# A change to a kernel

A Trainium2 kernel in raw Bass. Each change is traced through the code before it is run; then its result is given, and at the end why.

## The inputs

From the reference program:

~~~python
D_MODEL = 1024
BATCH = 1
SEQ = 512
DEPTH = 2
N_MEM = 256
RMS_EPS = 1e-6
N_SUBNORMS = 6
ML_HEADS = 4
ML_QK_DIM = D_MODEL // 2 // ML_HEADS
ML_V_DIM = D_MODEL // ML_HEADS
ML_CHUNK = 64
ML_GATE_CAP = 15.0
ML_IN_WIDTH = 2 * ML_HEADS * ML_QK_DIM + 2 * D_MODEL + 2 * ML_HEADS
SB_HEADS = 16
SB_HEAD_DIM = D_MODEL // SB_HEADS
SB_BLOCK = 128
XA_HEADS = 4
XA_HEAD_DIM = D_MODEL // XA_HEADS
D_FF = -(-8 * D_MODEL // (3 * 256)) * 256
N_ML_LAYERS = (DEPTH + 1) // 2
N_SB_LAYERS = DEPTH // 2
DEPTH_2 = 1
N_META = 16
HGRN_HEAD_V = 128
HGRN_WIDTH = D_MODEL // 2
HGRN_HEADS = HGRN_WIDTH // HGRN_HEAD_V
HGRN_EXPAND = 128
HGRN_KDIM = HGRN_HEADS * HGRN_EXPAND
CHUNK = 64
POOL_WINDOWS = (2, 4, 8, 16)
POOL_GROUPS = len(POOL_WINDOWS)
POOL_WIDTH = D_MODEL // 2
POOL_GROUP_DIM = POOL_WIDTH // POOL_GROUPS
D_FF_2 = 2816
CONV_WIDTH = 3
EPS = 1e-6
LOG_FLOOR = 1e-30
SPLITS = (HGRN_KDIM, HGRN_KDIM, HGRN_WIDTH, HGRN_WIDTH, POOL_WIDTH, D_MODEL, D_MODEL)
def setup_inputs(seed=0):
    out = dict(first_inputs(seed))
    for name, value in second_inputs(seed + 1).items():
        if name != "x":
            out[name + "_2"] = value
    return out
def setup_inputs(seed=0):
    import zlib
    import numpy as np
    out = dict(_drawn_inputs(seed))
    spreads = {}
    factors = {'ml_head_gain': 2.762,
     'meta_tokens_2': 2.862,
     'mix_norm_post_2': 3.044,
     'hgrn_out_norm_2': 5.481,
     'pool_scale_2': 4.024,
     'ffn_norm_post_2': 3.34,
     'ffn_conv_b_2': 8.0}
    for name, (base, spread) in spreads.items():
        noise = np.random.default_rng([zlib.crc32(name.encode()), seed]).standard_normal(out[name].shape)
        drawn = base * np.exp(spread * noise) if base else spread * noise
        out[name] = __import__('jax').numpy.asarray(drawn.astype(out[name].dtype))
    for name, factor in factors.items():
        out[name] = (out[name] * factor).astype(out[name].dtype)
    return out
~~~

## The kernel

This version passes the check below. Parts that the changes do not touch are left out, as marked.

~~~python
from contextlib import ExitStack
import numpy as np
import concourse.bass as bass
from concourse import mybir
from concourse.alu_op_type import AluOpType as ALU
F32 = mybir.dt.float32
F32R = mybir.dt.float32r
I32 = mybir.dt.int32
ACT = mybir.ActivationFunctionType
AX = mybir.AxisListType
P = 128
D = 1024
DT = D // P
S = 512
# ... lines 15 to 23 left out
SB_H, SB_D = 16, 64
XA_H, XA_D = 4, 256
# ... lines 26 to 28 left out
UT = 8
RING = 6
LAND = 6
# ... lines 32 to 51 left out
class Signal:
    def __init__(self, sem):
        self.sem, self.n = sem, 0
    def up(self, by=1):
        self.n += by
        return self.sem, by
    def now(self):
        return self.sem, self.n
    def at(self, n):
        return self.sem, n
# ... lines 62 to 64 left out
        self.at = -(-nc.sbuf_base // 64) * 64
    def place(self, name, shape, dt=F32, over=None):
        size = 4 * int(np.prod(shape[1:]))
        at = self.at if over is None else over
# ... lines 69 to 112 left out
SB_PS_PART = ((0, 768), (1024, 1536))
# ... lines 114 to 124 left out
    at, before = 0, []
# ... lines 126 to 137 left out
def build(nc, units, xT, memT, vecs_d, gates_w, gates_b, pool_w, conv_d, consts_d, masks_d, out):
    assert units.shape[0] == UNITS
    ctx = ExitStack()
    with ctx:
# ... lines 142 to 144 left out
        sem = lambda name: Signal(ctx.enter_context(nc.semaphore(name)))
# ... lines 146 to 175 left out
        ps = ctx.enter_context(nc.psum_tensor("ps", [P, 8, 512], F32))
# ... lines 177 to 239 left out
        split_rows = sb("sb_split", [P, 3, N], F32R, over=split_at)
        split_hi = [split_rows[:, n, 0:S] for n in range(3)] + [halves(f"sb_split{n}", 21504 + n * S, S) for n in range(5)]
# ... lines 242 to 248 left out
        STACKS_BEFORE = {0: 18, 1: 18, 3: 27, 4: 36, 5: 45, 6: 54, 7: 63}
# ... lines 250 to 252 left out
        scores = lambda h, part: flat[:, 3 * 512 * h + SB_PS_PART[part][0]:3 * 512 * h + SB_PS_PART[part][1]]
# ... lines 254 to 276 left out
        low = vecs[:, len(VEC) * DT + 4 * HALF_VEC["lower"]:len(VEC) * DT + 4 * HALF_VEC["lower"] + 4]
# ... lines 278 to 281 left out
        landed = [sem(f"unit_landed{j}") for j in range(LAND)]
        unit_hi, unit_lo, unit_done = sem("unit_hi"), sem("unit_lo"), sem("unit_multiplied")
        x_loaded = [sem(f"x_loaded{n}") for n in range(DT // 2)]
        vecs_loaded, consts_loaded, gates_loaded, mem_loaded, mix_loaded, stored = (
            sem(n) for n in ("vecs_loaded", "consts_loaded", "gates_loaded", "mem_loaded", "mix_loaded", "out_stored"))
        full = [sem(f"bank{b}_full") for b in range(8)]
        emptied = [sem(f"bank{b}_emptied") for b in range(8)]
        act_own, dve_own, pool_own = sem("act_own"), sem("dve_own"), sem("pool_own")
        eps_set = sem("eps_set")
        x_new, u_hi_at, u_lo_at, x_sq, x_sum, rstd_at = (sem(n) for n in ("x_new", "u_hi", "u_lo", "x_squared", "x_summed", "rstd"))
        y_sum, rstd_y_at, y_sq = sem("y_summed"), sem("rstd_y"), sem("y_squared")
        tail_gain, tail_rstd, tail_scaled, tail_x = (sem(n) for n in ("tail_y_gained", "tail_rstd", "tail_y_scaled", "tail_x"))
        mem_hi_at, mem_lo_at, mem_sq_at, mem_sum_at, rstd_m_at = (sem(n) for n in ("mem_hi", "mem_lo", "mem_squared", "mem_summed", "rstd_mem"))
        o_hi_at, o_lo_at = sem("mixed_hi"), sem("mixed_lo")
        ml_gate_v, ml_gate_s, ml_gw_hi, ml_gw_lo = (sem(n) for n in ("ml_gate_dve", "ml_gate_act", "ml_gw_hi", "ml_gw_lo"))
        ml_og_at, ml_arg, ml_exp, ml_sq, ml_r, ml_scaled = (
            sem(n) for n in ("ml_og", "ml_args", "ml_decays", "ml_num_squared", "ml_h_rstd", "ml_h_scaled"))
# ... lines 299 to 306 stand in the diff
            sem(n) for n in ("hg_qk", "hg_i", "hg_args", "hg_exp_k", "hg_exp_q", "hg_keys", "hg_queries", "hg_scores", "hg_i_tok",
                             "hg_k_tok", "hg_state", "hg_ends", "hg_o", "hg_o_squared", "hg_rstd", "hg_normed"))
        sg_at, z_at, b_hi_at, b_lo_at, gate_scaled = (sem(n) for n in ("sg", "z", "branch_hi", "branch_lo", "gate_scaled"))
        holder = {}
        ready_at, emptied_at, emptied_by, banks_at = {}, {}, {}, {}
        def holds(name, banks, ready):
            s = emptied[banks[0]]
            s.n += 1
            ready_at[name], emptied_at[name], emptied_by[name], banks_at[name] = ready, (s.sem, s.n), (s.sem, 1), banks
# ... lines 316 to 340 left out
        def tensor_engine():
# ... lines 342 to 350 left out
            def tile(u, q, k, rhs, parts, banks, first, last, at=0):
                await_weights(u, q // (UT // 2))
                hi = w_hi[:, u % RING, q * P:(q + 1) * P]
                lo = w_lo[:, u % LAND, q * P:(q + 1) * P]
                for h, (w, which) in enumerate(((hi, 0), (hi, 1), (lo, 0))):
# ... lines 356 to 406 left out
            def half_head(n, name, banks_of, abreast, part_of=None):
# ... lines 408 to 413 left out
                def half_tile(o, h, k):
                    part, bank, at = place(o, h)
                    if k == 0 and (h == 0 or at == 0):
                        await_empty([bank])
                    return tile(UNIT[name] + o, k, k, u_rhs, [part], [bank], k == 0, k == UT - 1, at)
                for h in range(2):
                    side_by_side = all_ if h else early
                    for k in range(UT):
                        pe.wait_ge(*u_lo_at.at(step(n, k, h)))
                        for o in range(side_by_side):
                            behind = 2 if o == side_by_side - 1 else 0
                            for kk in range(max(k - behind, 0), k - behind + 1) if k < UT - 1 else range(k - behind, UT):
                                ins = half_tile(o, h, kk)
                            if h and k == UT - 1:
# ... lines 428 to 431 left out
                    if h == 0:
                        for o in range(early, all_):
                            for k in range(UT):
# ... lines 435 to 438 left out
            def head(n, name, banks_of, abreast, part_of=None):
# ... lines 440 to 442 left out
                for k in range(UT):
# ... lines 444 to 488 left out
            def mlstm():
# ... lines 490 to 521 left out
                def scores(h):
                    B0 = 3 * (h % 2)
                    await_empty([B0, B0 + 1, B0 + 2])
                    for b in range(4):
                        a0 = 512 * B0 + AT[b]
                        ins = pe.matmul(flat[:, a0:a0 + S - b * P], ml_kT[:, h, b * P:(b + 1) * P], ml_qT[:, h, b * P:S],
                                        start=b != 3, stop=b != 1, skip_group_check=True)
                    ins.then_inc(*full[B0].up())
                    holds(("ml_s", h), [B0, B0 + 1, B0 + 2], full[B0].now())
# ... lines 531 to 578 left out
            def attend_memory(l):
# ... lines 580 to 599 left out
                def scores(h):
                    B0 = 2
                    pe.wait_ge(*xa_q_lo_at.at(8 * l + 2 * h + 2))
                    pe.wait_ge(*xa_kv_lo_at.at(8 * l + 4))
                    await_empty([B0, B0 + 1])
                    for b in range(4):
                        at = 0
                        for n in range(2):
                            o, cols = 2 * h + n, slice(b * P, (b + 1) * P)
                            for q_, k_ in ((xa_q_hi, xa_k_hi), (xa_q_hi, xa_k_lo), (xa_q_lo, xa_k_hi)):
                                ins = pe.matmul(ps[:, B0 + b // 2, (b % 2) * MEM:(b % 2 + 1) * MEM], q_[:, o, cols], k_[:, o, :],
                                                start=at == 0, stop=at == 5)
                                at += 1
                    ins.then_inc(*full[B0].up())
                    holds(("xa_s", l, h), [B0, B0 + 1], full[B0].now())
# ... lines 615 to 622 left out
                def times_v(h):
                    pe.wait_ge(*xa_kv_lo_at.at(8 * l + 8))
                    for n in range(2):
                        pe.wait_ge(*emptied_at["xa_pT", l, h, n])
                    for n in range(2):
                        await_empty([6 + n])
                        at, cols = 0, slice(h * XA_D + n * P, h * XA_D + (n + 1) * P)
                        for b in range(2):
                            for v_, p_ in ((xa_v_hi, pT_hi), (xa_v_hi, pT_lo), (xa_v_lo, pT_hi)):
                                ins = pe.matmul(ps[:, 6 + n, :], v_[:, b, cols], p_[:, 2 * (h % 2) + b, :], start=at == 0, stop=at == 5)
                                at += 1
                        ins.then_inc(*full[6 + n].up())
                        holds(("xa_o", l, h, n), [6 + n], full[6 + n].now())
# ... lines 636 to 638 left out
                def attended(o, k0, k1):
                    if k0 == 0:
                        await_empty(four(o))
                    for k in range(k0, k1):
                        if o == 0 or k == k0:
                            pe.wait_ge(*emptied_at["xa_o", l, k // 2, k % 2])
                        ins = tile(UNIT[f"xa_o{l}"] + o, k, k, xo_rhs, ONE, four(o), k == 0, k == UT - 1)
                    if k1 == UT:
# ... lines 647 to 649 left out
                scores(0)
                queries(3, 4)
                turned(0)
                scores(1)
                queries(5)
                times_v(0)
                turned(1)
                scores(2)
                queries(6)
                times_v(1)
                turned(2)
                queries(7)
                times_v(2)
                scores(3)
# ... lines 664 to 667 left out
                times_v(3)
# ... lines 669 to 692 left out
            def stick_breaking():
# ... lines 694 to 699 left out
                def z(h, i):
                    if i == UNSTACKED:
                        R, q_hi, k_hi = slice(64 * h, 64 * h + 64), u_hi[:, 4, XS], u_lo[:, 4, XS]
                        products = ((k_hi, q_hi), (k_hi, q_tile(i)), (k_tile(i), q_hi))
                        if h == 0:
                            pe.wait_ge(*sb_split.at(SPLITS_BEFORE[i]))
                    else:
                        qh0, k0, qh1, ql1 = STACKED[i]
                        R, k_ = slice(0, P), (k0, k_tile(i))[h]
                        products = ((k_, (qh0, qh1)[h]), (k_, (q_tile(i), ql1)[h]))
                        if h == 0:
                            pe.wait_ge(*sb_stacked.at(16 * STACKS_BEFORE[i]))
                    for n, blocks in enumerate(((3, 1, 2), (0,))):
                        if i:
                            pe.wait_ge(*(sb_a0, sb_a)[n].at(2 * (i - 1) + h + 1))
                        for b in blocks:
                            for at, (k_, q_) in enumerate(products):
                                pe.matmul(block(h, b), k_[R, b * P:(b + 1) * P], q_[R, b * P:S],
                                          start=b != 1 and at == 0, stop=False, skip_group_check=True)
                        for b in ((1, 2), (0,))[n]:
                            cols = 2 * P if b == 1 else P
                            at = 3 * 512 * h + SB_PS[3 if b == 1 else b]
                            ins = pe.matmul(flat[:, at:at + cols], ident_r, sb_fill[:, 0:cols], start=False, stop=False, skip_group_check=True)
                        ins.then_inc(*full[3 * h].up())
                        ready_at["sb_z", 2 * i + h, n] = full[3 * h].now()
                def sums(h, i):
                    at = 2 * i + h
                    pe.wait_ge(*sb_lo_at.at(2 * at + 1))
                    for b in (3, 2, 1, 0):
                        for j in range(3, b, -1):
                            for part in (sp_hi, sp_lo):
                                pe.matmul(block(h, b, (j - b) * P), neg_ones, part[:, h, SB_AT[j]:SB_AT[j] + S - j * P],
                                          start=False, stop=False, skip_group_check=True)
                        if b == 0:
                            pe.wait_ge(*sb_lo_at.at(2 * at + 2))
                        for part in (sp_hi, sp_lo):
                            ins = pe.matmul(block(h, b), neg_suffix, part[:, h, SB_AT[b]:SB_AT[b] + S - b * P],
                                            start=False, stop=part is sp_lo, skip_group_check=True)
                        if b < 2:
                            ins.then_inc(*full[3 * h + 1].up())
                            ready_at["sb_sums", at, 1 - b] = full[3 * h + 1].now()
                def mixed(o, k0, k1):
                    await_empty(four(o))
                    for k in range(k0, k1):
                        pe.wait_ge(*o_lo_at.at(8 + k + 1))
                        ins = tile(UNIT["sb_out"] + o, k, k, u_rhs, ONE, four(o), k == 0, k == UT - 1)
                    if k1 == UT:
                        ins.then_inc(*unit_done.up())
                        holds(("sb_out", o), four(o), unit_done.at(UNIT["sb_out"] + o + 1))
                def times_v(i):
                    pe.wait_ge(*sb_a.at(2 * i + 2))
                    if i >= 2:
                        pe.wait_ge(*o_lo_at.at(8 + i - 1))
                    for b in range(4):
                        for h in range(2):
                            ins = pe.matmul(ps[64 * h:64 * h + 64, 6 + i % 2, b * P:S], sb_v[:, b, i * P + 64 * h:i * P + 64 * h + 64],
                                            aT_of(h, i)[:, SB_AT[b]:SB_AT[b] + S - b * P], start=b == 0, stop=b == 3, skip_group_check=True)
                    ins.then_inc(*full[6 + i % 2].up())
                    ready_at["sb_av", i] = full[6 + i % 2].now()
                def first_scores():
                    await_empty([0, 1, 2])
                    pe.wait_ge(*sb_c.at(1))
                    z(0, 0)
                def second_scores():
                    sums(0, 0)
                    await_empty([3, 4, 5])
                    z(1, 0)
# ... lines 767 to 793 stand in the diff
                for at in range(filled[0], min(filled[0] + count, FILLERS * 6 * UT)):
                    o, half, k, n = at // (6 * UT), at // (3 * UT) % 2, at // 3 % UT, at % 3
                    u, bank, (c0, c1) = UNIT["mix_in"] + FIRST_FILLER + o, 6 + half, TWO[half]
                    if k == 0 and n == 0:
                        await_empty([bank])
                        if half == 0:
                            await_weights(u, 1)
                    w, r = ((w_hi[:, u % RING], u_hi), (w_hi[:, u % RING], u_lo), (w_lo[:, u % LAND], u_hi))[n]
                    ins = pe.matmul(ps[:, bank, 0:c1 - c0], w[:, k * P:(k + 1) * P], r[:, k, c0:c1],
                                    start=k == 0 and n == 0, stop=k == UT - 1 and n == 2)
                    if k == UT - 1 and n == 2:
# ... lines 805 to 876 left out
            def mix():
# ... lines 878 to 883 left out
                fill(FILLERS * 6 * UT)
# ... lines 885 to 900 left out
                output("mix_out", 0, SQUARE, u_rhs, GATE_PARTS, eight(0), {k: o_lo_at.at(16 + k + 1) for k in range(UT)})
# ... lines 902 to 914 left out
        def scalar_engine():
            table = act.preload_act_table_set
# ... lines 917 to 923 left out
            def rsqrt_mean(name, parts, width, dst, raised, last=None):
                for b, (c0, c1) in enumerate(parts):
                    act.wait_ge(*ready_at[name, b])
                    act.activation(dst[:, c0:c1], ps[:, banks_at[name, b][0], 0:c1 - c0], ACT.Ln, bias=eps[:, 0:1],
                                   scale=1.0 / width).then_inc(*emptied_by[name, b])
# ... lines 929 to 931 left out
                act.activation(dst[:, a:z] if last is None else last, dst[:, a:z], ACT.Exp, scale=-0.5).then_inc(*raised.up())
# ... lines 933 to 935 left out
            def upper_step(n, k, h=0):
# ... lines 937 to 942 left out
                act.activation(u_hi[:, k, a:z], x[:, k, a:z], ACT.Copy, scale=col(gain, k)).then_inc(*u_hi_at.up())
# ... lines 944 to 952 left out
            def out_and_norm(p, name, outs, y, y_parts, following, steps=None):
# ... lines 954 to 974 left out
                if not following:
# ... lines 976 to 983 left out
                    act.activation(rstd_y[:, c0:c1], rstd_y[:, c0:c1], ACT.Exp, scale=-0.5).then_inc(*tail_rstd.up())
# ... lines 985 to 1034 left out
            def tokens(name, b, g, v_tok):
                act.wait_ge(*ready_at[name, g, b])
                act.activation(v_tok[:, b, g * 4 * P:(g + 1) * 4 * P], ps[:, banks_at[name, g, b][0], :], ACT.Copy,
                               scale=rT[:, b:b + 1]).then_inc(*emptied_by[name, g, b])
            def mlstm():
# ... lines 1040 to 1078 left out
                def decays(h):
                    act.wait_ge(*ml_arg.at(h + 1))
                    act.activation(ml_w[:, h % 2, :], ml_w[:, h % 2, :], ACT.Exp, scale=-1.0).then_inc(*ml_exp.up())
                for j in range(8):
                    hi_to(UNIT["ml_v"] + j + LEAD + 1)
                    if j == 0:
                        act.wait_ge(*ml_gate_v.at(4))
                        act.activation(w1, lf, ACT.Abs).then_inc(*ml_gate_s.up())
                        act.wait_ge(*ml_gate_s.now())
                        act.activation(w1, w1, ACT.Exp, scale=-1.0).then_inc(*ml_gate_s.up())
                    if j == 1:
                        act.wait_ge(*ml_gate_s.now())
                        act.activation(w1, w1, ACT.Ln, bias=1.0).then_inc(*ml_gate_s.up())
                    if j == 4:
                        act.wait_ge(*ml_gate_v.at(9))
                        act.activation(floor_rows, w2, ACT.Exp, scale=-1.0).then_inc(*ml_gate_s.up())
                    if j == 6:
                        for h in range(ML_H):
                            act.wait_ge(*ready_at["ml_bc", h, 1])
                            act.activation(floor_bc[:, h, :], ps[:, banks_at["ml_bc", h, 1][0], :], ACT.Square, scale=EPS ** 0.5).then_inc(*emptied_by["ml_bc", h, 1])
# ... lines 1099 to 1107 left out
                def denominator_square(h):
# ... lines 1109 to 1112 left out
                    act.activation(d, ps[:, 3 * (h % 2), :], ACT.Square, scale=EPS ** 0.5).then_inc(*emptied_by["ml_den", h])
# ... lines 1114 to 1118 left out
                def rstd_head(h):
                    d = den[h % 2]
                    act.wait_ge(*emptied_at["ml_ss", h])
                    act.activation(d, d, ACT.Ln).then_inc(*act_own.up())
                    act.wait_ge(*act_own.now())
                    act.activation(d, d, ACT.Exp, scale=-0.5).then_inc(*ml_r.up())
# ... lines 1125 to 1145 left out
            def memory_steps(l, o):
                if not 3 <= o < 7:
                    return
                for k in (2 * o - 6, 2 * o - 5):
                    if k == 0:
                        act.wait_ge(*mem_loaded.at(16 * (l + 1)))
                    act.activation(m_hi[:, k, :], mem_in[:, k, :], ACT.Copy, scale=col("mem", k)).then_inc(*mem_hi_at.up())
# ... lines 1153 to 1155 left out
            def attend_memory(l):
                n = 3 * l + 1
                scale = XA_D ** -0.5
# ... lines 1159 to 1187 left out
                def exponential(h):
                    j, B0 = h % 2, banks_at["xa_s", l, h][0]
                    act.wait_ge(*xa_max.at(4 * l + h + 1))
                    if h >= 2:
                        act.wait_ge(*ready_at["xa_pT", l, h - 2, 1])
                    for b in range(4):
                        ins = act.activation(Pn[:, 4 * j + b, :], ps[:, B0 + b // 2, (b % 2) * MEM:(b % 2 + 1) * MEM], ACT.Exp,
                                             bias=mx[:, 4 * j + b:4 * j + b + 1], scale=scale, accum_out=sm[:, 4 * j + b:4 * j + b + 1])
                    ins.then_inc(*emptied_by["xa_s", l, h])
# ... lines 1197 to 1209 left out
                exponential(0)
# ... lines 1211 to 1214 left out
                exponential(1)
# ... lines 1216 to 1218 left out
                exponential(2)
# ... lines 1220 to 1225 left out
                exponential(3)
# ... lines 1227 to 1229 left out
            def ffn(i):
                n, p = (2, 5, 7)[i], (2, 5, 7)[i]
                norm_end(n, f"up{i}")
                if i == 2:
                    table("gelu_apprx_tanh_and_others")
# ... lines 1235 to 1246 left out
                        act.wait_ge(*hid_at.at(FT * i + f_ + 1))
                        act.activation(hid_hi[:, f_, :], tmp[:, 2 * (f_ % 2) + 1, 0:S], ACT.Copy).then_inc(*hid_hi_at.up())
                table("natural_log_exp_and_others")
                out_and_norm(p, f"down{i}", DOWN, y_ffn, ONE, ("sb_q", "mix_in", None)[i], mix_loads if i == 1 else None)
            def stick_breaking():
                norm_end(3, "sb_q")
# ... lines 1253 to 1280 stand in the diff
                    if n == 0 and old >= 0:
                        act.wait_ge(*ready_at["sb_av", old])
                    act.wait_ge(*ready_at["sb_sums", at, n])
                    act.activation(aT_of(h, i)[:, a:z_], scores(h, n), ACT.Exp).then_inc(*(sb_a0, sb_a)[n].up())
                def out_hi(i):
                    act.wait_ge(*ready_at["sb_av", i])
                    act.activation(u_hi[:, i, XS], ps[:, 6 + i % 2, :], ACT.Copy).then_inc(*o_hi_at.up())
                for j in range(6):
                    hi_to(UNIT["sb_v"] + j + LEAD + 1)
                    if j == 3:
# ... lines 1291 to 1332 stand in the diff
            EVACUATE = ({0: 1, 2: 2}, {0: 6, 3: 7, 5: 8}, {0: 13, 2: 14, 4: 15})
            evacuated = [0]
            def evacuate(n):
                for i in range(evacuated[0], n):
                    (c0, c1), name = TWO[i % 2], ("fill", i // 2, i % 2)
                    act.wait_ge(*ready_at[name])
                    act.activation(mix_dst(FIRST_FILLER + i // 2)[:, c0:c1], ps[:, 6 + i % 2, 0:HALF], ACT.Copy).then_inc(*emptied_by[name])
                    evacuated[0] = i + 1
            def hgrn(n_pass, nt, T, c0):
# ... lines 1342 to 1352 left out
                for n, B in enumerate(levels):
                    e_, hb = ee[n % 2], B // 2
                    own = by_head(e_).rearrange("p h (n b) -> p h n b", b=B)
                    act.wait_ge(*hg_arg.at(before + n_pass + n + 1))
                    act.activation(own[:, :, :, 0:hb], own[:, :, :, 0:hb], ACT.Exp, scale=-1.0).then_inc(*hg_eA.up())
                    act.activation(own[:, :, :, hb:B], own[:, :, :, hb:B], ACT.Exp).then_inc(*hg_eB.up())
# ... lines 1359 to 1364 left out
                act.activation(ee[0][:, 0:w], ee[0][:, 0:w], ACT.Exp).then_inc(*hg_eA.up())
                act.activation(decay_all[:, 0:HG_H * nt].rearrange("p (h c o) -> p h c o", h=HG_H, o=1), last, ACT.Exp)
                act.activation(by_head(ee[1]), b_, ACT.Exp).then_inc(*hg_eB.up())
# ... lines 1368 to 1388 left out
                for c in range(nt):
                    s0, s1 = c * HG_H * T, (c + 1) * HG_H * T
                    act.wait_ge(*ready_at["hg_ss", n_pass, c])
                    act.activation(ee[1][:, s0:s1], ps[:, 2 + c, 0:s1 - s0], ACT.Ln, bias=eps[:, 0:1], scale=1.0 / P).then_inc(*act_own.up())
                act.wait_ge(*act_own.now())
                act.activation(ee[1][:, 0:w], ee[1][:, 0:w], ACT.Exp, scale=-0.5).then_inc(*hg_r.up())
# ... lines 1395 to 1398 left out
            def mix():
                act.wait_ge(*mix_gam.at(1))
                act.activation(gam, gam, ACT.Exp).then_inc(*mix_exp.up())
                norm_end(6, "mix_in")
                for o in range(FIRST_FILLER):
                    hi_after("mix_in", PAIRS[:20], o)
                    if o == 4:
                        table("sigmoid_and_others")
                        act.wait_ge(*emptied_at["mix_in", 3])
                        act.activation(flat_hn(5), flat_hn(0), ACT.Sigmoid, scale=-1.0).then_inc(*mix_sig.up())
                        act.wait_ge(*mix_sig.now())
                        act.activation(flat_hn(0), flat_hn(0), ACT.Sigmoid).then_inc(*mix_sig.up())
                    if o == 8:
                        table("natural_log_exp_and_others")
                        act.wait_ge(*mix_clip.at(2))
                        act.activation(low_f, low_f, ACT.Ln).then_inc(*mix_log.up())
                        act.wait_ge(*mix_clip.at(3))
                        act.activation(flat_hn(0), flat_hn(0), ACT.Ln).then_inc(*mix_log.up())
# ... lines 1417 to 1421 left out
                table("sigmoid_and_others")
# ... lines 1423 to 1446 left out
                table("natural_log_exp_and_others")
# ... lines 1448 to 1456 left out
        def vector_engine():
            def own():
                dve.wait_ge(*dve_own.now())
# ... lines 1460 to 1465 left out
            def add(p, y, k, h=0):
# ... lines 1467 to 1480 left out
                dve.scalar_tensor_tensor(addend, y_, col(POST[p], k), r, ALU.mult, ALU.mult).then_inc(*dve_own.up())
                own()
                dve.tensor_tensor(x[:, k, c0:c1], x[:, k, c0:c1], addend, ALU.add).then_inc(*x_new.up())
            def square_sums(n):
                c0, c1 = PRE[n][1][0][0], N
                for k in range(1, DT):
# ... lines 1487 to 1493 left out
                    dve.tensor_tensor(sum_, sum_, s_, ALU.add).then_inc(*x_sum.up())
            def out_and_norm(p, name, y, a, w, following=True):
                first, n = DT - LAST[p], p + 1
                dve.memset(acc[:, :], 0.0).then_inc(*dve_own.up())
                def square(o, ready, c0, c1):
                    dve.wait_ge(*ready)
                    dve.tensor_tensor(sq[:, o % 2, c0:c1], y[:, o, c0 - a:c1 - a], y[:, o, c0 - a:c1 - a], ALU.mult).then_inc(*dve_own.up())
# ... lines 1501 to 1505 left out
                def added_up(o, h, c0, c1):
                    dve.tensor_tensor(acc[:, c0:c1], acc[:, c0:c1], sq[:, o % 2, c0:c1], ALU.add).then_inc(*y_sum.up())
# ... lines 1508 to 1541 left out
            def y_out(p, name, y, a, w, after=lambda o: None):
                dve.memset(acc[:, :], 0.0).then_inc(*dve_own.up())
                for o in range(DT):
                    dve.wait_ge(*emptied_at[name, o])
                    dve.tensor_tensor(sq[:, o % 2, 0:w], y[:, o, :], y[:, o, :], ALU.mult).then_inc(*dve_own.up())
                    own()
                    dve.tensor_tensor(acc[:, a:a + w], acc[:, a:a + w], sq[:, o % 2, 0:w], ALU.add).then_inc(*y_sum.up())
                    dve.wait_ge(*y_sum.at(Y_SUMS[p] + o + 1))
                    after(o)
            def mlstm():
                dve.memset(eps[:, :], EPS).then_inc(*eps_set.up())
                dve.memset(zrow[:, :], 0.0).then_inc(*dve_own.up())
# ... lines 1554 to 1568 left out
                for o in range(DT):
                    scaled("ml_og", o, ml_og[:, o, :], ONE)
                    if o == 0:
                        dve.wait_ge(*ready_at["ml_gates"])
                        dve.tensor_tensor(ig, ps[0:4, 4, :], rstd[0:4, XS], ALU.mult).then_inc(*dve_own.up())
                        dve.tensor_tensor(rows[32:36, 1, 0:S], ps[32:36, 4, :], rstd[32:36, XS], ALU.mult).then_inc(*emptied_by["ml_gates"])
                    if o == 1:
                        own()
                        dve.tensor_scalar(ig, ig, gb[0:4, 0:1], 1.0 / GATE_CAP, ALU.add, ALU.mult).then_inc(*ml_gate_v.up())
                    if o == 2:
                        dve.wait_ge(*ml_gate_s.at(2))
                        dve.tensor_scalar(ig, ig, GATE_CAP, None, ALU.mult).then_inc(*dve_own.up())
                    if o == 3:
                        dve.tensor_scalar(lf, lf, gb[0:4, 1:2], 1.0 / GATE_CAP, ALU.add, ALU.mult).then_inc(*ml_gate_v.up())
# ... lines 1583 to 1592 left out
                def masked(h):
# ... lines 1594 to 1597 left out
                    ins.then_inc(*dve_own.up())
                for j in range(8):
# ... lines 1600 to 1603 left out
                    if j == 2:
                        dve.wait_ge(*ml_gate_v.now())
                        dve.tensor_tensor_scan(w2, ones_row(4), lf, 0.0, ALU.mult, ALU.add).then_inc(*ml_gate_v.up())
# ... lines 1607 to 1609 left out
                    if j == 3:
# ... lines 1611 to 1613 left out
                        dve.tensor_tensor(w2, w2, w1, ALU.add).then_inc(*ml_gate_v.up())
# ... lines 1615 to 1628 left out
                def weights(h):
                    w = ml_w[:, h % 2, :]
                    own()
                    dve.wait_ge(*ready_at["ml_s", h])
                    dve.tensor_tensor(w, flat[:, 512 * 3 * (h % 2):512 * 3 * (h % 2) + SPAN], w, ALU.mult).then_inc(*emptied_by["ml_s", h])
                def floor(h):
# ... lines 1635 to 1637 left out
                    dve.tensor_tensor(den[h % 2], den[h % 2], floor_bc[:, h, :], ALU.max).then_inc(*dve_own.up())
# ... lines 1639 to 1645 left out
                def mean_square(h):
# ... lines 1647 to 1649 left out
                    dve.scalar_tensor_tensor(d, ps[:, 6 + h % 2, :], 1.0 / ML_DV, d, ALU.mult, ALU.add).then_inc(*emptied_by["ml_ss", h])
# ... lines 1651 to 1690 left out
            def attend_memory(l):
                n, p = 3 * l + 1, 3 * l
                scale = XA_D ** -0.5
                def x_step(k):
# ... lines 1695 to 1699 left out
                    if k:
# ... lines 1701 to 1703 left out
                        dve.tensor_tensor(acc[:, XS], acc[:, XS], ps[:, SQ_BANK[n] + k % 2, 0:S], ALU.add).then_inc(*x_sum.up())
# ... lines 1705 to 1734 left out
                def maximum(h):
# ... lines 1736 to 1740 left out
                    dve.tensor_reduce(m_, ps[:, B0:B0 + 2, :].rearrange("p c (b n) -> p (c b) n", n=MEM), AX.X, ALU.max).then_inc(*dve_own.up())
                    own()
                    dve.tensor_scalar(m_, m_, -scale, None, ALU.mult).then_inc(*xa_max.up())
                def normed(h):
# ... lines 1745 to 1747 left out
                    dve.reciprocal(s_, s_).then_inc(*dve_own.up())
                    own()
# ... lines 1750 to 1787 left out
            def ffn(i):
# ... lines 1789 to 1792 left out
                value = lambda f_: tmp[:, 2 * (f_ % 2) + 1, 0:S]
                conv_of = lambda f_: sq[:, f_ % 2, 0:S]
                def take_gate(f_):
                    o = 2 * f_
                    if i == 2 and f_ == 0:
                        dve.wait_ge(*emptied_at[name, 0])
                        dve.tensor_tensor(gate(0), gate(0), rstd[:, G0:N], ALU.mult).then_inc(*dve_own.up())
# ... lines 1800 to 1809 left out
                def convolve(f_):
                    if f_:
                        dve.wait_ge(*emptied_at[name, 2 * f_])
                    else:
                        own()
# ... lines 1815 to 1817 left out
                    dve.tensor_scalar(c, lag(0), tap(2), tap(3), ALU.mult, ALU.add).then_inc(*dve_own.up())
                    own()
                    dve.scalar_tensor_tensor(c, lag(1), tap(1), c, ALU.mult, ALU.add).then_inc(*dve_own.up())
                    own()
                    dve.scalar_tensor_tensor(c, lag(2), tap(0), c, ALU.mult, ALU.add).then_inc(*conv_at.up())
                def take_value(f_):
                    o = 2 * f_ + 1
                    dve.wait_ge(*ready_at[name, o])
                    dve.tensor_tensor(value(f_), ps[:, banks_at[name, o][0], :], rs, ALU.mult).then_inc(*emptied_by[name, o])
                def product(f_):
                    dve.wait_ge(*emptied_at[name, 2 * f_ + 1])
                    dve.wait_ge(*silu_at.at(FT * i + f_ + 1))
                    dve.tensor_tensor(value(f_), value(f_), gate(f_) if i < 2 else conv_of(f_), ALU.mult).then_inc(*hid_at.up())
                def lower(f_):
                    dve.wait_ge(*hid_hi_at.at(FT * i + f_ + 1))
                    dve.tensor_tensor(hid_lo[:, f_, :], value(f_), hid_hi[:, f_, :].bitcast(F32), ALU.subtract).then_inc(*hid_lo_at.up())
                if i == 2:
                    take_value(0)
                for f_ in range(FT):
# ... lines 1837 to 1845 left out
                    lower(f_)
                out_and_norm(p, f"down{i}", y_ffn, META, S, i < 2)
            def stick_breaking():
                def split(v, hi, lo):
                    dve.tensor_copy(hi, v).then_inc(*dve_own.up())
                    own()
                    dve.tensor_tensor(lo, v, hi.bitcast(F32), ALU.subtract).then_inc(*sb_split.up())
# ... lines 1853 to 1857 left out
                    if o < 2:
                        dve.wait_ge(*emptied_at["sb_q", o])
                        split(sb_qT[:, o, :], STACKED[o][0], q_tile(o))
                for o in range(DT):
                    scaled("sb_k", o, sb_kT[:, o, :], ONE)
                    if o < 2:
# ... lines 1864 to 1899 stand in the diff
                    if free is not None:
                        dve.wait_ge(*ready_at["sb_z", 2 * free + 1, 1])
                    if i >= 5:
                        dve.wait_ge(*sb_stacked.at(16 * STACKS_BEFORE[i - 2]))
                    if i == UNSTACKED:
                        split(sb_qT[:, i, :], u_hi[:, 4, XS], q_tile(i))
                        split(sb_kT[:, i, :], u_lo[:, 4, XS], k_tile(i))
                    else:
                        split(sb_qT[:, i, :], STACKED[i][0], q_tile(i))
                        split(sb_kT[:, i, :], STACKED[i][1], KEYS_LO[i])
                dve.wait_ge(*emptied_at["sb_q", DT - 1])
                dve.wait_ge(*emptied_at["sb_k", DT - 1])
                for b in range(4):
# ... lines 1913 to 1925 stand in the diff
                W, w = nt * T, HG_H * nt * T
                by_head = lambda v: v[:, 0:w].rearrange("p (h t) -> p h t", h=HG_H)
                by_tile = lambda v: v[:, 0:w].rearrange("p (h c t) -> p h c t", h=HG_H, t=T)
                tile4 = lambda v: v.rearrange("p h (c t) -> p h c t", t=T)
                q_, k_, b_ = (v[:, :, c0:c0 + W] for v in (q_hg, kT_hg, f))
                sc3 = sc[0:T, 0:w].rearrange("p (g t) -> p g t", t=T)
# ... lines 1932 to 1935 left out
                if n_pass == 0:
                    own()
# ... lines 1938 to 1981 left out
                for c in range(nt):
# ... lines 1983 to 1986 left out
                    for h in range(HG_H):
# ... lines 1988 to 1990 left out
                        else:
                            dve.scalar_tensor_tensor(state[:, hs], state[:, hs], decay_all[:, dc:dc + 1], ps[:, c, hs], ALU.mult, ALU.add).then_inc(*hg_st.up())
# ... lines 1993 to 1998 left out
            def mix():
                dve.tensor_tensor(gam, low, low, ALU.subtract).then_inc(*mix_gam.up())
                dve.wait_ge(*mix_exp.at(1))
                dve.reciprocal(lb, gam).then_inc(*dve_own.up())
                own()
                dve.tensor_tensor(gam, gam, lb, ALU.mult).then_inc(*dve_own.up())
                own()
                dve.tensor_tensor(lb, gam, gam, ALU.subtract).then_inc(*dve_own.up())
                own()
                dve.tensor_scalar(lb, lb, 0.0, 1.0, ALU.max, ALU.min).then_inc(*dve_own.up())
                own()
                dve.tensor_scalar(lb1, lb, -1.0, 1.0, ALU.mult, ALU.add).then_inc(*dve_own.up())
                own()
                dve.wait_ge(*rstd_at.at(7))
                def pool_sums(gi, width):
                    src, d, n = vp[:, gi, :], 1, 0
                    dve.wait_ge(*mix_scaled.at(2))
                    while d < width:
                        dst = sq[:, n % 2, :]
                        own()
                        dve.tensor_copy(dst[:, 0:d], src[:, 0:d])
                        dve.tensor_tensor(dst[:, d:N], src[:, d:N], src[:, 0:N - d], ALU.add).then_inc(*dve_own.up())
                        src, d, n = dst, 2 * d, n + 1
                def pool_means(gi, width):
                    src = sq[:, gi_buf(gi), :]
                    own()
                    dve.tensor_tensor(src[:, 0:META], src[:, 0:META], inv[:, gi, :], ALU.mult)
                    dve.tensor_scalar(src[:, META:N], src[:, META:N], 1.0 / width, None, ALU.mult).then_inc(*dve_own.up())
                    own()
# ... lines 2028 to 2033 left out
                for o in (2, 0, 1, *range(3, FIRST_FILLER)):
# ... lines 2035 to 2039 left out
                    if o == 5:
# ... lines 2041 to 2043 left out
                        ins.then_inc(*dve_own.up())
                    if o == 6:
                        dve.wait_ge(*mix_sig.at(2))
                        for h in range(HG_H):
                            ins = dve.tensor_scalar(f[:, h, :], f[:, h, :], lb1[:, h:h + 1], lb[:, h:h + 1], ALU.mult, ALU.add)
                        ins.then_inc(*dve_own.up())
                    if o == 7:
                        own()
# ... lines 2052 to 2057 left out
                    if o == 9:
                        dve.wait_ge(*mix_log.at(2))
                        dve.tensor_tensor(flat_hn(0), flat_hn(0), low_f, ALU.add).then_inc(*dve_own.up())
                    if o in (10, 11):
# ... lines 2062 to 2065 left out
                        ins.then_inc(*dve_own.up())
# ... lines 2067 to 2104 left out
                for o in range(16):
# ... lines 2106 to 2116 left out
                    if br:
                        dve.tensor_tensor(zt[:, G0:], zt[:, G0:], sq[:, 0, G0:], ALU.add).then_inc(*z_at.up())
# ... lines 2119 to 2129 left out
        def gpsimd_engine():
# ... lines 2131 to 2137 left out
            def memory_sums(l, name):
                for o in range(3, 7):
                    lo_to(UNIT[name] + o + LEAD + 1)
                    for k in (2 * o - 6, 2 * o - 5):
                        if k:
# ... lines 2143 to 2145 left out
                            pool.tensor_tensor(m_sum, m_sum, m_sq[:, k % 2, :], ALU.add).then_inc(*mem_sum_at.up())
# ... lines 2147 to 2163 left out
            def last_squares(p, following):
                lo_to(UNIT[following] + LAST[p] + 2)
                c0, c1 = Y_HALVES[p][1]
                for o in range(DT - LAST[p], DT):
                    pool.wait_ge(*y_squared_at[p, o, 1])
                    pool.wait_ge(*y_sum.at(Y_SUMS[p] + 8 + o - (DT - LAST[p])))
                    pool.tensor_tensor(acc[:, c0:c1], acc[:, c0:c1], sq[:, o % 2, c0:c1], ALU.add).then_inc(*y_sum.up())
# ... lines 2171 to 2316 left out
~~~

## The check

Each version is built for the chip and then run in the instruction-level simulator with its race detector on. The run must end, and the outputs must be finite and agree with the reference within bounds. A version can fail by a data race, a semaphore race, a deadlock, NaN or inf, wrong values, a read of memory that it has not written, or a refusal by the build. The simulator fills memory that was never written with NaN and refuses most reads of bytes that still belong to an earlier tile.

## Change 1, to the kernel above

~~~diff
--- before.py
+++ after.py
@@ -299,8 +299,8 @@
         xa_max, xa_p, xa_pT_at = (sem(n) for n in ("xa_max", "xa_weights", "xa_wT_hi"))
         xa_q_hi_at, xa_q_lo_at, xa_kv_hi_at, xa_kv_lo_at = (sem(n) for n in ("xa_q_hi", "xa_q_lo", "xa_kv_hi", "xa_kv_lo"))
         hid_at, silu_at, hid_hi_at, hid_lo_at, conv_at = (sem(n) for n in ("hid", "gate_act", "hid_hi", "hid_lo", "gate_conv"))
-        sb_split, sb_stacked, sb_c, sb_ab, sb_lo_at, sb_a0, sb_a = (
-            sem(n) for n in ("sb_split", "sb_stacked", "sb_consts", "sb_log1p", "sb_lo", "sb_weights0", "sb_weights"))
+        sb_split, sb_stacked, sb_c, sb_sp, sb_lo_at, sb_a0, sb_a = (
+            sem(n) for n in ("sb_split", "sb_stacked", "sb_consts", "sb_softplus", "sb_lo", "sb_weights0", "sb_weights"))
         mix_gam, mix_exp, mix_sig, mix_clip, mix_log, mix_pool, mix_g, mix_scaled, mix_gated = (
             sem(n) for n in ("mix_bound", "mix_exp", "mix_sigmoid", "mix_clipped", "mix_logs", "mix_pooled", "mix_g", "mix_scaled", "mix_gated"))
         hg_qk, hg_i, hg_arg, hg_eA, hg_eB, hg_k, hg_q, hg_sc, hg_it, hg_kt, hg_st, hg_ke, hg_o, hg_osq, hg_r, hg_end = (
@@ -767,27 +767,21 @@
                 by_token("sb_v", u_tok, 4, [((3, 1), first_scores), ((7, 1), second_scores)],
                          lambda g, b: (4, 5, 6, 7, 3, 4, 6, 7)[4 * g + b], [(0, range(4)), (1, (0, 1)), (1, (2, 3))])
                 for i in range(SB_H // 2):
-                    more = i + 1 < SB_H // 2
                     if i:
                         sums(0, i)
-                    if more:
+                    sums(1, i)
+                    if i + 1 < SB_H // 2:
                         z(0, i + 1)
-                    if i == 1:
+                        z(1, i + 1)
+                    else:
+                        pe.wait_ge(*sb_a.at(2 * i + 1))
+                        for o in range(3):
+                            mixed(o, 0, UT - 1)
+                    if i == 0:
                         await_empty([6, 7])
-                    if i:
-                        times_v(i - 1)
-                    if not more:
-                        pe.wait_ge(*sb_a.at(2 * i + 1))
-                        mixed(0, 0, UT - 2)
-                    sums(1, i)
-                    if more:
-                        z(1, i + 1)
-                mixed(1, 0, UT - 2)
-                mixed(2, 0, UT - 2)
-                times_v(SB_H // 2 - 1)
-                for k in (UT - 2, UT - 1):
-                    for o in range(3):
-                        mixed(o, k, k + 1)
+                    times_v(i)
+                for o in range(3):
+                    mixed(o, UT - 1, UT)
                 outputs("sb_out", SQUARE, u_rhs, ONE, four, 3)
             filled = [0]
             def fill(count):
@@ -1253,28 +1247,20 @@
                 for name in ("sb_q", "sb_k"):
                     for o in range(DT):
                         hi_after(name, SQUARE, o)
-                table("natural_log_exp_and_others")
+                table("softplus")
                 for n, (name, by) in enumerate((("ones", -1.0), ("neg_suffix", 1.0), ("ident", 1.0))):
                     act.activation(sums_c[:, n * P:(n + 1) * P], const(name), ACT.Copy, scale=by)
                 for n in range(3):
                     ins = act.activation(sb_fill[:, n * P:(n + 1) * P], const("neg_suffix"), ACT.Copy, scale=1e30 if n < 2 else 0.0)
                 ins.then_inc(*sb_c.up())
-                own_at = {}
                 def part(h, n):
                     return sp_[:, h, SB_PART[n][0]:SB_PART[n][1]]
-                def absolute(h, i, n):
-                    act.wait_ge(*ready_at["sb_z", 2 * i + h, n])
-                    if n == 0 and i:
-                        act.wait_ge(*ready_at["sb_sums", 2 * i + h - 2, 1])
-                    act.activation(part(h, n), scores(h, n), ACT.Abs).then_inc(*act_own.up())
-                    own_at["abs", h, n] = act_own.now()
-                def exponential(h, i, n):
-                    act.wait_ge(*own_at["abs", h, n])
-                    act.activation(part(h, n), part(h, n), ACT.Exp, scale=-1.0).then_inc(*act_own.up())
-                    own_at["exp", h, n] = act_own.now()
-                def log1p(h, i, n):
-                    act.wait_ge(*own_at["exp", h, n])
-                    act.activation(part(h, n), part(h, n), ACT.Ln, bias=1.0).then_inc(*sb_ab.up())
+                def softplus(h, i):
+                    for n in range(2):
+                        act.wait_ge(*ready_at["sb_z", 2 * i + h, n])
+                        if n == 0 and i:
+                            act.wait_ge(*ready_at["sb_sums", 2 * i + h - 2, 1])
+                        act.activation(part(h, n), scores(h, n), ACT.Softplus).then_inc(*sb_sp.up())
                 def weights(h, i, n):
                     at, (a, z_) = 2 * i + h, SB_PART[n]
                     old = i - 2 if h == 0 else i - 1
@@ -1291,42 +1277,22 @@
                         act.wait_ge(*emptied_at["sb", "columns"])
                         for b in (1, 3):
                             tokens("sb_v", b, 0, sb_v)
-                        for n in range(2):
-                            absolute(0, 0, n)
-                        for n in range(2):
-                            exponential(0, 0, n)
-                        for n in range(2):
-                            log1p(0, 0, n)
+                        softplus(0, 0)
                 tokens("sb_v", 1, 1, sb_v)
-                for n in range(2):
-                    weights(0, 0, n)
-                for n in range(2):
-                    absolute(1, 0, n)
-                    exponential(1, 0, n)
-                    log1p(1, 0, n)
+                softplus(1, 0)
                 hi_to(UNIT["sb_v"] + 7 + LEAD + 1)
                 tokens("sb_v", 3, 1, sb_v)
                 for i in range(SB_H // 2):
-                    if i:
-                        absolute(1, i, 0)
-                        exponential(1, i, 0)
-                        absolute(1, i, 1)
-                        log1p(1, i, 0)
-                        weights(0, i, 0)
-                        exponential(1, i, 1)
-                        weights(0, i, 1)
-                        log1p(1, i, 1)
-                    if i + 1 < SB_H // 2:
-                        absolute(0, i + 1, 0)
-                        exponential(0, i + 1, 0)
-                        absolute(0, i + 1, 1)
-                        log1p(0, i + 1, 0)
-                        exponential(0, i + 1, 1)
-                        log1p(0, i + 1, 1)
-                    weights(1, i, 0)
-                    weights(1, i, 1)
+                    table("natural_log_exp_and_others")
                     if i:
                         out_hi(i - 1)
+                    for h in range(2):
+                        for n in range(2):
+                            weights(h, i, n)
+                    if i + 1 < SB_H // 2:
+                        table("softplus")
+                        softplus(0, i + 1)
+                        softplus(1, i + 1)
                 out_hi(SB_H // 2 - 1)
                 memory_load(1)
                 y_out(3, "sb_out", SQUARE, y_mix, ONE, lambda o: memory_steps(1, o))
@@ -1864,36 +1830,24 @@
                         dve.wait_ge(*emptied_at["sb_k", o])
                         split(sb_kT[:, o, :], STACKED[o][1], KEYS_LO[o])
                 rstd_columns("sb", 4)
-                def softplus(h, i):
+                def halves_of(h, i):
                     def chunk(n):
                         a, z_ = SB_PART[n]
                         return [t[:, h, a:z_] for t in (sp_, sp_hi, sp_lo)]
-                    def value(n):
-                        v = chunk(n)[0]
-                        dve.wait_ge(*sb_ab.at(2 * (2 * i + h) + n + 1))
-                        dve.scalar_tensor_tensor(v, scores(h, n), 0.0, v, ALU.max, ALU.add).then_inc(*dve_own.up())
-                    def upper(n):
+                    for n in range(2):
+                        v, hi, lo = chunk(n)
+                        dve.wait_ge(*sb_sp.at(2 * (2 * i + h) + n + 1))
+                        dve.tensor_copy(hi, v).then_inc(*dve_own.up())
                         own()
-                        dve.tensor_copy(chunk(n)[1], chunk(n)[0]).then_inc(*dve_own.up())
-                    def lower(n):
-                        v, hi, lo = chunk(n)
                         dve.tensor_tensor(lo, v, hi.bitcast(F32), ALU.subtract).then_inc(*sb_lo_at.up())
-                    value(0)
-                    upper(0)
-                    value(1)
-                    own()
-                    lower(0)
-                    upper(1)
-                    own()
-                    lower(1)
                 def out_lo(i):
                     dve.wait_ge(*o_hi_at.at(16 + i + 1))
                     dve.tensor_tensor(u_lo[:, i, XS], ps[:, 6 + i % 2, :], u_hi[:, i, XS].bitcast(F32), ALU.subtract).then_inc(*o_lo_at.up())
                 for b in (0, 2):
                     tokens("sb_v", b, 0, sb_v)
-                softplus(0, 0)
+                halves_of(0, 0)
                 tokens("sb_v", 0, 1, sb_v)
-                softplus(1, 0)
+                halves_of(1, 0)
                 tokens("sb_v", 2, 1, sb_v)
                 def split_pair(i):
                     free = {4: 0, 5: 1, 6: 1, 7: 3}.get(i)
@@ -1913,13 +1867,12 @@
                     dve.wait_ge(*ready_at["sb_v", 1, b])
                 for i in range(SB_H // 2):
                     if i:
-                        softplus(1, i)
-                    if i + 1 < SB_H // 2:
-                        softplus(0, i + 1)
-                    if i:
                         out_lo(i - 1)
                     for j in ((2, 3), (4,), (5,), (6,), (7,))[i] if i < 5 else ():
                         split_pair(j)
+                    if i + 1 < SB_H // 2:
+                        halves_of(0, i + 1)
+                        halves_of(1, i + 1)
                 out_lo(SB_H // 2 - 1)
                 y_out(3, "sb_out", y_mix, META, S, lambda o: memory_steps(1, o))
             def hgrn(n_pass, nt, T, c0, first):
~~~

### Trace

1. Hunks in order.
 - Semaphores: `sb_ab` ("sb_log1p") becomes `sb_sp` ("sb_softplus").
 - Tensor engine: each trip becomes sums(0,i), sums(1,i), z(0,i+1), z(1,i+1), times_v(i). `mixed` for o 0..2 runs k 0..6 in the last trip and k=7 after the loop. PSUM banks 0..7 are involved.
 - Scalar engine: the table name becomes "softplus". Abs/Exp/Ln become one `ACT.Softplus` per part from PSUM into `sp_`. `weights` and `out_hi` are regrouped, with table loads around them.
 - Vector engine: `softplus` (PSUM max and add, then split) becomes `halves_of`, a split only. The loop order changes.

2. Names. `sb_sp` is raised only in the scalar `softplus` and waited on only in `halves_of`. No printed line still uses `sb_ab`. `own_at`, `absolute`, `exponential` and `log1p` of this block are gone together with their callers. Inside the scalar `stick_breaking`, `softplus(h, i)` takes two arguments and every call gives two.

3. Counts. Softplus calls run (0,0), (1,0), (0,1), (1,1) and so on, two increments each. `sb_sp.at(2 * (2 * i + h) + n + 1)` is 1 and 2 for (0,0), 3 and 4 for (1,0), 5 and 6 for (0,1), and 31 and 32 for (1,7). `sb_lo_at` rises once per part in the same order, so `sums` waits for 2at+1 and 2at+2. `weights` raises `sb_a0` once and `sb_a` once per (h,i), and z(h,i+1) waits for 2i+h+1 on each. These agree.

4. Does the new order cycle at the start? `second_scores` runs sums(0,0), which waits for `sb_lo_at` 2 from halves_of(0,0) after softplus(0,0), which needs z(0,0) from `first_scores`. z(1,0) then needs banks 3, 4 and 5. Bank 3 is emptied by the vector token copy for group 1, b=0, which precedes halves_of(1,0). Bank 4 is emptied by scalar tokens(1,1), which precedes softplus(1,0). weights(0,0) now follows softplus(1,0), and z(1,0) does not wait for any `sb_a`. No cycle shows.

5. Trip i=0. sums(1,0) waits for `sb_lo_at` 4. z(0,1) waits for `sb_a0` 1 and `sb_a` 1, and z(1,1) for 2 and 2. The scalar side gives all four weights with no need beyond the sums. times_v(0) waits for `sb_a` 2 and for banks 6 and 7, emptied by tokens(2,1) and tokens(3,1), both ahead of the loops. The vector engine splits pairs 2 and 3 before halves_of(0,1), so z(0,2) in the next trip has its inputs on the way.

6. Middle trip i=4. out_hi(3) needs times_v(3), which sits after z(1,4) on the tensor queue. z(1,4) needs weights(1,3), one trip earlier. `old` for h=1 is 3, which is also times_v(3). split_pair(7) needs `ready_at["sb_z", 7, 1]`, which is z(1,3), issued in trip 2. times_v(4) needs `o_lo_at` 8+3, which is out_lo(2), done in vector trip 3. No cycle here either.

7. Last trip i=7. The wait for `sb_a` 15 covers weights(0,7,1). `mixed` up to k=6 needs `o_lo_at` 15, which is out_lo(6), fed by out_hi(6), which waits only on times_v(6). times_v(7) follows, and k=7 waits for `o_lo_at` 16. This ends. The lines defining `four` are left out.

8. Removed orderings in `sp_`. A later softplus overwrites `sp_[:, h]` after `ready_at["sb_sums", 2i+h-2, 1]`. That sums call waited for `sb_lo_at` 2at+2, so the vector reads of `sp_` are finished. The next `tensor_copy` into `sp_hi` is behind the new `sb_sp`, hence behind those sums. The SBUF side closes.

9. PSUM side: is the scalar read of both parts finished before `sums` writes them? The regions are `SB_PS_PART = ((0, 768), (1024, 1536))`. Blocks 3, 1 and 2, widths 128, 384 and 256, fill the 768 columns of part 0. Block 0, 512 wide, is part 1, the third bank of head h. This agrees with z's `((3, 1, 2), (0,))` and with the ready marks `1 - b`.

10. `sums(h, i)` opens with `pe.wait_ge(*sb_lo_at.at(2 * at + 1))`. When b reaches 0, the inner loop for j=3, 2, 1 issues `pe.matmul(block(h, b, (j - b) * P), neg_ones, ...)` into block 0. Only after that does `if b == 0: pe.wait_ge(*sb_lo_at.at(2 * at + 2))` run. So six matmuls accumulate into columns 128..511 of part 1 with only the first count awaited.

11. What did that first count imply before? The old order was value(0), upper(0), value(1), own(), lower(0). value(1) waited for log1p of part 1 and read `scores(h, 1)`. own() waited for its completion, and only then did lower(0) raise `sb_lo_at`. Count 2at+1 therefore meant that every read of part 1's raw scores had ended.

12. Now `halves_of` at n=0 waits for `sb_sp` 2at+1, copies, subtracts and raises `sb_lo_at` 2at+1. It has not waited for n=1. For (0,0) the chain is scalar part 0 gives `sb_sp` 1, vector gives `sb_lo_at` 1, tensor starts. The scalar instruction for part 1, which reads `scores(0, 1)` in bank 2, raises `sb_sp` 2, and nothing on that chain waits for it.

13. Is there another edge? The tensor queue itself orders z before `sums`, but that gives write before write only. The scalar FIFO puts part 1 after part 0, and the increment reached is part 0's. In `second_scores`, `sums(0, 0)` comes first with no `await_empty` in front. In the loop, sums(0,i) follows times_v(i-1), whose waits concern weights of i-1 and an older `o_lo_at`. sums(1,i) follows sums(0,i), which waits for head 0's counts only. None orders part 1 of the same head.

14. The accesses overlap: a scalar read of columns 1024..1535 and tensor writes of columns 1152..1535, same bank, all partitions. The Trainium skill's PSUM page says a TensorE write and a ScalarE read of one bank and quadrant at once is a collision and must be guarded by semaphore. Timing may often let the scalar read finish first, since two vector operations and the matmuls of blocks 3, 2 and 1 come between, but no wait makes it so.

15. Other risks. The Trainium skill's ScalarE pages list neither a "softplus" set nor a Softplus function, so a build refusal is possible but unsupported by a printed line. The -1e30 fill drives softplus towards 0. Large positive scores could matter if Softplus were evaluated naively, and that is not shown.

16. Weighing. The missing order between softplus part 1 and the early block-0 matmuls exists on every schedule, first at (h=0, i=0), and a detector that follows waits should report it. An unknown table name would come earlier if refused, but nothing printed shows that. The forecast is a data race on the scores in PSUM.

Verdict before the run: it fails with a data race (chance of passing: 13 in 100).

### Result

The version failed with a data race.

~~~text
PsumBankConflict: PSUM bank conflict (core 0): PE WRITE(ps) and the earlier Activation READ(ps) both use PSUM bank 2, partitions 0-31, and nothing orders them: the earlier instruction is Activation instruction #467 and engine PE is only synchronized with Activation instructions through #466.
Prior Instruction I-15488 : ACT Activation wait:S[bank0_full]>=9 out=[dt.float32@arena_68_set+17152:[[24640, 128], [1, 512]]] in=[dt.float32@ps_set+1024:[[4096, 128], [1, 512]], 0, 1, 0] func=ActivationFunctionType.Softplus  update:S[sb_softplus]++1
Current Instruction I-4898 :  PE Matmult out=[dt.float32@ps_set+1408:[[4096, 128], [1, 128]]] in=[dt.float32r@sp_hi_83_set:[[2560, 128], [1, 128]], dt.float32r@sums_c_94_set:[[512, 128], [1, 128]]] start_tensor_calc=False stop_tensor_calc=False tile_size=(128, 128) tile_position=(0, 0) 
~~~

## Trying a fix

Steps 10 to 14 found this fault. PE WRITE is the j=3 matmul into block 0, columns 1408 to 1535; Activation READ #467 is the Softplus of part 1, columns 1024 to 1535, in bank 2. PE knows only #466. The repair waits for `sb_sp` at 2 * at + 2 before block 0.

~~~diff
--- before.py
+++ after.py
@@ -727,4 +727,6 @@
                     pe.wait_ge(*sb_lo_at.at(2 * at + 1))
                     for b in (3, 2, 1, 0):
+                        if b == 0:
+                            pe.wait_ge(*sb_sp.at(2 * at + 2))
                         for j in range(3, b, -1):
                             for part in (sp_hi, sp_lo):
~~~

The tensor engine now waits for the Softplus of part 1 itself, for both heads and every trip, before its first write into block 0. That Softplus needs only z and older sums, so no cycle arises, and counts 2 to 32 match the scalar order. The later `sb_lo_at` wait still guards the halves. Remaining risks are Softplus accuracy or overflow and a regrouped order that touches left-out buffers; neither has shown itself so far. Chance of passing: 80 in 100.

The patched version failed with a data race.

~~~text
RaceCondition: Single-core race (core 0)
WRITE(u_hi_50) without proper synchronization with prior op READ(u_hi_50) that updates sb_stacked to 928, but this WRITE only waited on sb_stacked >= 864. The prior op is SDMA packets on HWDGE queue of SP (qSPDynamicHW) engines 0,1,2,3,4,5,6,7,8,9,10,11,12,13,14,15 (#226 on engine 0).
Prior Instruction I-22198 :  SP DMACopy out=[dt.float32@sb_k_lo_86_set+265728:[[4096, 64], [1, 512]]] in=[dt.float32@u_hi_50_set+272992:[[4224, 64], [1, 512]]] queue=qSPDynamicHW mode=Copy oob_is_err=True cce_op=AluOpType.bypass single_packet=False ant_dge_precooked=False  update:S[sb_stacked]+=16
Current Instruction I-15666 : ACT Activation wait:S[bank7_full]>=9 out=[dt.float32r@u_hi_50_set+2656:[[4224, 128], [1, 512]]] in=[dt.float32@ps_set+3584:[[4096, 128], [1, 512]], 0, 1, 0] func=ActivationFunctionType.Copy  update:S[mixed_hi]++1
~~~

### A second try, on top of the first

The PSUM fault is gone; another race that it hid shows. Offset 2656 is 5 * 528 + 16 and the input is bank 7, so the WRITE is `out_hi(5)` into `u_hi[:, 5, XS]`. An SP copy still reads that row. Its count, 928, is 16 * 58, among pair 7's copies, above 16 * 54 and up to 16 * 63. `out_hi(5)` follows times_v(5), behind z(1, 6), which guarantees only 864. Before the change, `absolute(0, i + 1, 0)` stood ahead of `out_hi(i - 1)` and waited for z(0, 7), hence for 1008. The line moved to the head of the trip lost that. The repair puts `out_hi(i - 1)` behind both softplus calls. This restores the order for every row, and through `o_hi_at` for `out_lo`, where a single wait would mend only row 5.

~~~diff
--- before.py
+++ after.py
@@ -1287,6 +1287,4 @@
                 for i in range(SB_H // 2):
                     table("natural_log_exp_and_others")
-                    if i:
-                        out_hi(i - 1)
                     for h in range(2):
                         for n in range(2):
@@ -1296,4 +1294,6 @@
                         softplus(0, i + 1)
                         softplus(1, i + 1)
+                    if i:
+                        out_hi(i - 1)
                 out_hi(SB_H // 2 - 1)
                 memory_load(1)
~~~

In trip 6 `out_hi(5)` now follows softplus(0, 7), hence z(0, 7) and count 1008. No cycle appears: z(1, i+1) needs only weights of trip i and splits made earlier, while `out_lo(i - 1)` merely waits longer. In the last trip weights(1, 7) needs times_v(6), ahead of `mixed`, so out_hi(6) still comes. Counts stay the same. Left over are later sections not yet reached and Softplus values, which no run has compared. Chance of passing: 77 in 100.

The patched version passed the check.

The run confirms both races gone; it was not run on a chip. The patch cures them with more order than needed: `out_hi(i - 1)` gives up its early place and waits for both softplus calls in trips 1 to 6. "a single wait would mend only row 5" wrongly counts against that wait: `out_hi(6)` and `out_hi(7)` already followed softplus(0, 7), hence z(0, 7) and count 1008, and the run reported no earlier row. A wait for that count ahead of `out_hi(5)` would cure the reported race. z(1, i+1) also stands behind z(0, i+1), which waits for `sb_stacked` unless i+1 is `UNSTACKED`. The lines that issue those copies and the table `STACKED` are left out, so that no cycle runs through them rests on the run, which ended.

## Why change 1 failed

The Trainium skill's PSUM page decides the first fault: two engines on one bank and quadrant must be ordered, and a TensorE write over a ScalarE read mostly corrupts the read. `value(1)` and `own()` ahead of `lower(0)` gave that order before. For the second, a compute engine's SBUF write must be ordered behind the completion of an earlier SP copy that reads its bytes, by its own wait or through another engine's. On the chip, the first could go wrong whenever timing makes the accesses overlap (not run).

The trace in hindsight. The forecast was right, and by the real cause. Steps 10 to 13 decided it and hold: six matmuls precede the second wait, the old `value(1)` and `own()` had covered part 1, and no other edge exists. Step 14's overlapping ranges hold too.

Step 8's "The SBUF side closes" claims more than its check of `sp_` and its halves supports: it leaves out the writes to `u_hi`, where the first try's run found a second race. Step 6 follows `out_hi` for cycles, without asking what its earlier place does to the copies that read `u_hi`. Step 15's doubt about a refusal is settled: the program was built and ran `func=ActivationFunctionType.Softplus`. The patched version still uses it and passed, so its values stayed within the bounds for these inputs. Step 7 left `four` open because its lines are left out.

To carry over. When a change removes a consumer's read of PSUM and moves the work to another engine, list every count whose arrival used to imply that read was finished. Check that each early write into the same bank and quadrant is ordered behind the new reader, by a wait on its semaphore or by one that implies it.
